# A change to a kernel

A Trainium2 kernel in raw Bass. Each change is traced through the code before it is run; then its result is given, and at the end why.

## The inputs

From the reference program:

~~~python
D_MODEL = 2048
BATCH = 1
SEQ = 256
DEPTH = 1
ML_HEADS = 8
ML_QK_DIM = D_MODEL // 2 // ML_HEADS
ML_V_DIM = D_MODEL // ML_HEADS
ML_QK_WIDTH = ML_HEADS * ML_QK_DIM
ML_WIDTH = ML_HEADS * ML_V_DIM
GATE_SOFTCAP = 15.0
DN_HEADS = 16
DN_HEAD_DIM = D_MODEL // DN_HEADS
DN_WIDTH = DN_HEADS * DN_HEAD_DIM
CONV_WIDTH = 4
CHUNK = 64
NORM_EPS = 1e-6
IN_SIZES = (ML_QK_WIDTH, ML_QK_WIDTH, ML_WIDTH, ML_WIDTH, ML_WIDTH, ML_HEADS, ML_HEADS,
            3 * DN_WIDTH, DN_WIDTH, DN_HEADS, DN_HEADS,
            D_MODEL, D_MODEL)
IN_DIM = sum(IN_SIZES)
OUT_DIM = ML_WIDTH + DN_WIDTH
GRID_W = 64
CTX_LEN = 256
MIX_WIDTH = D_MODEL
DA_HEADS = 8
DA_QK_DIM = 64
DA_V_DIM = 2 * DA_QK_DIM
DA_WIDTH = DA_HEADS * DA_V_DIM
NA_HEADS = 8
NA_HEAD_DIM = 128
NA_WIDTH = NA_HEADS * NA_HEAD_DIM
NA_WIN_ROWS = 8
NA_WIN_COLS = 16
Q_BLOCK = 128
ROPE_BASE = 10000.0
SUBLN_EPS = 1e-5
IN_COLS = 4 * DA_WIDTH + 4 * NA_WIDTH
NA_OFF = 4 * DA_WIDTH
_drawn_inputs = setup_inputs
def setup_inputs(seed=0):
    out = dict(first_inputs(seed))
    for name, value in second_inputs(seed + 1).items():
        if name != "x":
            out[name + "_2"] = value
    return out
def setup_inputs(seed=0):
    import zlib
    import numpy as np
    out = dict(_drawn_inputs(seed))
    spreads = {}
    factors = {'ml_i_bias': 8.0,
     'ml_norm_w': 8.0,
     'dn_norm_w': 4.661,
     'norm_g_2': 8.0,
     'b_mod_2': 4.325,
     'lam_q1_2': 64.0,
     'lam_k1_2': 64.0,
     'lam_q2_2': 6.157,
     'lam_k2_2': 5.509,
     'subln_g_2': 36.472,
     'rpb_2': 8.0,
     'final_g_2': 8.449}
    for name, (base, spread) in spreads.items():
        noise = np.random.default_rng([zlib.crc32(name.encode()), seed]).standard_normal(out[name].shape)
        drawn = base * np.exp(spread * noise) if base else spread * noise
        out[name] = __import__('jax').numpy.asarray(drawn.astype(out[name].dtype))
    for name, factor in factors.items():
        out[name] = (out[name] * factor).astype(out[name].dtype)
    return out
~~~

## The kernel

This version passes the check below. Parts that the changes do not touch are left out, as marked.

~~~python
from collections import namedtuple
from contextlib import ExitStack
import concourse.bass as bass
from concourse import mybir
F32 = mybir.dt.float32
F32R = mybir.dt.float32r
ALU = mybir.AluOpType
ACT = mybir.ActivationFunctionType
AX = mybir.AxisListType.X
T = 256
D = 2048
KT = D // 128
NEG = -1.0e30
KB = 1024
# ... lines 15 to 20 left out
        for kind in range(3):
# ... lines 22 to 41 left out
    for kind, col, mode in (("kaC", 1024, "ch"), ("vaC", 2048, "tok"), ("kbC", 5120, "ch"), ("vbC", 6144, "tok")):
        for m in range(2):
            t.append(Unit(kind, m, "w_in2", 0, col + 512 * m, mode, "u"))
    for kind, col, mode in (("kaX", 1024, "ch"), ("vaX", 2048, "tok"), ("qa", 0, "ch"), ("kbX", 5120, "ch"),
                            ("vbX", 6144, "tok"), ("qb", 4096, "ch"), ("sa", 3072, "tok"), ("sb", 7168, "tok")):
# ... lines 47 to 59 left out
def end(kind, n):
    return LAST[NUMBER[kind, n]]
class Steps:
    def __init__(self, sem, steps):
        self.sem, self.place, self.count = sem, {s: i for i, s in enumerate(steps)}, 0
        assert len(self.place) == len(steps)
    def at(self, step, k=0):
        return self.sem, k * len(self.place) + self.place[step] + 1
    def inc(self, step, k=0):
        self.count += 1
        assert self.at(step, k)[1] == self.count, (step, k, self.count)
        return self.sem, 1
# ... lines 72 to 78 left out
HA = (2, 3, 4, 5, 5, 6, 9, 9)
ML = (2, 6, 8, 10, 18, 25, 30)
H1 = (5, 6, 6, 6, 8, 8, 8, 10, 13, 17, 17, 18)
# ... lines 82 to 90 stand in the diff
        for k in range(count):
            plan[first + int(k / rate)].append(stage)
    def at(stage, first, slots):
        for k in slots:
            plan[first + k].append(stage)
# ... lines 96 to 99 left out
    for n in range(4):
        at(("mask", n), end("qkv", 3 * n + 2), MASK)
        at(("exp", n), end("qkv", 3 * n + 2), EXP)
        at(("quad", n), end("qkv", 3 * n + 2), QUAD if n < 3 else QUAD3)
    for k in range(12):
        at(("cv", k), end("qkv", k), CONVS if k % 3 < 2 else CONVS[:6])
    at("hb", end("dnz", 3), HB)
    for g in range(12):
        for i in range(8):
            steps("mod", 128 + 18 * g + 2 * i, 1)
        steps("mod", 128 + 18 * g + 17, 1)
    steps("mlrow", end("mlk", 0), 1)
# ... lines 112 to 118 stand in the diff
    for n in range(4):
        steps(("yae", n), end("ya", n), 5)
    at("h1", end("ya", 3), H1)
    at("hx", end("ya", 3), HX)
    for k, (kind, m) in enumerate((("kaX", 0), ("kaX", 1), ("qa", 0), ("qa", 1))):
        steps(("rope", k), end(kind, m) + 1, 1)
    at("atta", end("qa", 1), ATTA)
# ... lines 126 to 132 stand in the diff
    for name in PLAN[s]:
        if name in stages:
            next(stages[name], None)
def hybrid_program(nc, A, out):
    with ExitStack() as ctx:
        def sb(name, shape, dt=F32):
            return ctx.enter_context(nc.sbuf_tensor(name, shape, dt))
        def overlay(nbytes, *alts):
            got = {}
            for alt in alts:
                with ExitStack() as st:
                    used = 0
                    for name, shape, dt in alt:
                        got[name] = st.enter_context(nc.sbuf_tensor(name, shape, dt))
                        n = 4
                        for s in shape[1:]:
                            n *= s
                        used += n
                    assert used <= nbytes, (alt, used)
            ctx.enter_context(nc.sbuf_tensor("region_" + alts[0][0][0], [128, nbytes // 4], F32))
            return got
        def pad(n, k):
            return (n, [128, k * 256], F32)
        ident = sb("ident", [128, 128])
        ones = sb("ones", [128, 128])
# ... lines 158 to 172 left out
        modc = sb("modc", [128, 80])
# ... lines 174 to 190 left out
        U = overlay(32 * KB,
                    [("uH", [128, KT, T], F32R), ("uL", [128, KT, T], F32R)],
                    [("kTaX", [128, 8, T], F32), ("vaX", [128, 2, 1024], F32),
# ... lines 194 to 200 stand in the diff
                     ("NB", [128, 32, 32], F32), ("X", [128, 8, 128], F32), ("XT", [128, 8, 128], F32),
                     ("XB", [128, 8, 32], F32), ("TB", [128, 8, 32], F32), ("Y6", [128, 8, 64], F32),
                     ("vt", [128, 2, 4, 128], F32),
                     ("sq0", [128, 4, T], F32), ("OB", [128, 2, D], F32)],
                    [pad("p8", 20), ("wsm", [128, KT, 48], F32), ("wsH", [128, KT, 128], F32R),
                     ("wsL", [128, KT, 128], F32R), ("rw", [128, 12, 256], F32)],
# ... lines 207 to 219 stand in the diff
                     ("kTbC", [128, 8, T], F32), ("vbC", [128, 2, 1024], F32)],
                    [pad("p6", 48), ("OB2", [128, 2, 1024], F32), ("SGb", [128, 2, 1024], F32),
                     ("xhat", [128, 2, D], F32)],
                    [("hfin", [128, 2, D], F32), ("res", [128, 2, D], F32), pad("p7", 32),
                     ("growb", [128, D], F32)])
        Z = overlay(16 * KB,
                    [("W1", [128, 4, 128], F32), ("U1", [128, 4, 128], F32), ("R2", [128, 4, 128], F32),
                     ("U2", [128, 4, 128], F32), ("NTd", [128, 8, 32], F32), ("sq1", [128, 4, T], F32)],
                    [("wm0", [128, 2, 512], F32), ("wm1", [128, 2, 512], F32), ("macc", [128, 2, 512], F32)],
                    [("cin", [128, 2, D], F32)],
# ... lines 230 to 236 stand in the diff
        qk, vv, yth, E, PT, NT, NB = (R[n] for n in ("qk", "vv", "yth", "E", "PT", "NT", "NB"))
        X, XT, XB, TB, Y6, vt, OB = (R[n] for n in ("X", "XT", "XB", "TB", "Y6", "vt", "OB"))
        squares = (R["sq0"], Z["sq1"])
        W1, U1, R2, U2, NTd = (Z[n][:, :, :] for n in ("W1", "U1", "R2", "U2", "NTd"))
        s_junk, wsm, wsH, wsL, rw, xin = (R[n] for n in ("s_junk", "wsm", "wsH", "wsL", "rw", "xin"))
        thb, yacc = R["thb"], R["yacc"]
        qT, kT, vml, hA, mth, mtmp, Em, PTm = (R[n] for n in ("qT", "kT", "vml", "hA", "mth", "mtmp", "Em", "PTm"))
        hres, tha = R["hres"], R["tha"]
        OA, qT2, kTaC, vaC, kTbC, vbC = (R[n] for n in ("OA", "qT2", "kTaC", "vaC", "kTbC", "vbC"))
        OB2, SGb, xhat = R["OB2"], R["SGb"], R["xhat"]
# ... lines 247 to 259 stand in the diff
        x_rows = A["x"].rearrange("b (t p) d -> p (b t) d", p=128)
        out_rows = out.rearrange("b (t p) d -> p (b t) d", p=128)
        rpb = A["rpb_by_offset"]
        mul, add, sub, mx, mn = ALU.mult, ALU.add, ALU.subtract, ALU.max, ALU.min
# ... lines 264 to 267 left out
        def four(bank):
            return bank[:, :].rearrange("p (h c) -> p h c", h=4)
        def half(bank, j):
            return bank[:, 256 * j:256 * j + 256]
        def sem(name):
            return ctx.enter_context(nc.semaphore(name))
        def steps(name, *names):
            return Steps(sem(name), names)
        x_in = [sem(f"x_in{n}") for n in range(4)]
        ident_in, vcol_in, rb_in, wsm_in = (sem(n + "_in") for n in ("ident", "vcol", "rb", "wsm"))
        mask_in, unit_in, perm_in, cos_in, sin_in, nmask_in, lam_in = (
            sem(n + "_in") for n in ("mask", "unit", "perm", "cos", "sin", "nmask", "lam"))
        raw_in = [sem(f"raw_in{b}") for b in range(NR)]
        wm_in = [sem(f"wm_in{b}") for b in range(2)]
        bias_in = [sem(f"bias_in{b}") for b in range(4)]
        cin_in, x2_in, fw_in, fg_in, h1_in = (sem(n + "_in") for n in ("cin", "x2", "fw", "fg", "h1"))
        spilled = [sem(f"spilled{i}") for i in range(2)]
        stored = [sem(f"stored{n}") for n in range(4)]
# ... lines 286 to 290 left out
        slot = steps("slot", "mm")
        tr_pe, tr_act, tr_dve = steps("tr_pe", "t"), steps("tr_act", "h"), steps("tr_dve", "k", "l")
        TU, THB, THA, TCTX, THX, TOA, TOB = 0, 8, 16, 24, 32, 40, 44
        def claim(e, bank, b, freed, *known):
            if bank[b] is not None and bank[b] not in known:
                e.wait_ge(*bank[b])
            bank[b] = freed
        def turn_pe(e, bank, base, src, pairs, *ready):
            for k in range(pairs):
                b = k % 4
                if k == 0:
                    for said in ready:
                        e.wait_ge(*said)
                claim(e, bank, b, tr_dve.at("l", base + k))
                for j in range(2):
                    for i in range(2):
                        t = e.transpose(SB[b][:, 256 * j + 128 * i:256 * j + 128 * i + 128],
                                        src[:, i, 128 * (2 * k + j):128 * (2 * k + j) + 128], ident[:, :])
                t.then_inc(*tr_pe.inc("t", base + k))
                yield
# ... lines 311 to 322 left out
        def turn_dve(e, base, H, L, pairs, scale, shift):
            for k in range(pairs):
                e.wait_ge(*tr_act.at("h", base + k))
                if shift:
                    if k:
                        e.wait_ge(*tr_dve.at("l", base + k - 1))
                    for j in range(2):
                        c = 2 * k + j
                        v = e.tensor_scalar(half(tsc, j), half(SB[k % 4], j), scale(c), shift(c), mul, add)
                    v.then_inc(*tr_dve.inc("k", base + k))
                    e.wait_ge(*tr_dve.at("k", base + k))
                    for j in range(2):
                        c = 2 * k + j
                        v = e.tensor_tensor(L[:, c, :], half(tsc, j), f32(H[:, c, :]), sub)
                    v.then_inc(*tr_dve.inc("l", base + k))
                else:
                    for j, name in enumerate(("k", "l")):
                        c = 2 * k + j
                        e.scalar_tensor_tensor(out=L[:, c, :], in0=half(SB[k % 4], j), scalar=scale(c),
                                               in1=f32(H[:, c, :]), op0=mul, op1=sub).then_inc(*tr_dve.inc(name, base + k))
                yield
# ... lines 344 to 350 left out
        rows_out = sem("rows_out")
# ... lines 352 to 381 left out
        def gates_act(e):
            e.wait_ge(wsm_in, 16)
            e.wait_ge(*zero.at("H"))
            for k in range(2):
                e.activation(spread(wsH, k), dense(wsm, k), ACT.Copy).then_inc(*g_act.inc(f"H{k}"))
# ... lines 387 to 391 left out
            e.activation(rw[BG, GB_, :], SB[0][BG, 0:256], ACT.Copy).then_inc(*g_act.inc("gb"))
            e.wait_ge(*g_act.at("t"))
            e.activation(rw[FG, IP, :], rw[IG, TT, :], ACT.Copy, scale=15.0).then_inc(*g_act.inc("ip"))
# ... lines 395 to 414 left out
        def gates_dve(e):
# ... lines 416 to 435 left out
            e.tensor_scalar(colBe[:, :, :], colBe[:, :, :], 1.0, None, add).then_inc(*g_dve.inc("b1"))
            e.wait_ge(*g_dve.at("b1"))
# ... lines 438 to 620 left out
        def conv_pe(e, bank, r):
            n, kind = divmod(r, 3)
            if kind < 2:
# ... lines 624 to 627 left out
                for b in range(2):
                    claim(e, bank, 2 + b, l2_act.at(f"ln{b}", m))
                    t = e.matmul(SB[2 + b][:, :], ones[:, :], squares[m % 2][:, 2 * b:2 * b + 2, :], start=True, stop=True,
                                 skip_group_check=True)
# ... lines 632 to 644 left out
        def quad_pe(e, bank, n):
# ... lines 646 to 652 left out
            for h in range(4):
# ... lines 654 to 659 left out
                e.matmul(SB[a + 1][:, 0:256], qk[:, 4 + h, 128:256], qk[:, h::4, 128:256], start=True, stop=True,
                         skip_group_check=True).then_inc(*qd_pe.inc(f"k{h}", n))
# ... lines 662 to 679 left out
            for m in range(8):
                c = slice(32 * m, 32 * m + 32)
                for B in range(2):
                    s = slice(64 * B + 32, 64 * B + 64)
                    p = e.matmul(SB[2 + B][64 * B:64 * B + 32, c], Y5[s, m, :], XT[s, m, s], start=True, stop=True,
                                 skip_group_check=True)
                p = e.matmul(SB[2][32:64, c], XT[32:64, m, 32:64], Y5[32:64, m, :], start=True, stop=True,
                             skip_group_check=True)
# ... lines 688 to 707 left out
            for h in range(4):
                m = e.matmul(SB[0][:, 128 * h:128 * h + 128], XT[:, 2 * h, :], vt[:, 0, h, :], start=True, stop=True,
                             skip_group_check=True)
# ... lines 711 to 714 left out
            for h in range(4):
                m = e.matmul(SB[1][:, 128 * h:128 * h + 128], NT[:, h, 128:256], W1[:, h, :], start=True, stop=True,
                             skip_group_check=True)
            m.then_inc(*qd_pe.inc("r", n))
            yield
            e.wait_ge(*qd_dve.at("R", n))
            claim(e, bank, 2, qd_dve.at("U2", n))
            for h in range(4):
                m = e.matmul(SB[2][:, 128 * h:128 * h + 128], XT[:, 2 * h + 1, :], R2[:, h, :], start=True, stop=True,
                             skip_group_check=True)
            m.then_inc(*qd_pe.inc("u", n))
            claim(e, bank, 3, qd_dve.at("o0", n))
            for h in range(4):
                m = e.matmul(SB[3][:, 128 * h:128 * h + 128], PT[:, h, 0:128], U1[:, h, :], start=True, stop=True,
                             skip_group_check=True)
# ... lines 730 to 748 left out
        def quad_act(e, n):
            for i in range(2):
                e.wait_ge(*qd_pe.at(f"tv{i}", n))
                if i == 0 and n:
                    e.wait_ge(*qd_dve.at("R", n - 1))
                e.activation(vt[:, i], SB[1 + i][:, :], ACT.Copy).then_inc(*qd_act.inc(f"vt{i}", n))
# ... lines 755 to 757 left out
            e.wait_ge(*qd_dve.at("p3", n))
# ... lines 759 to 783 left out
            e.activation(Y6[64:128, :, :], SB[0][64:128, :], ACT.Copy).then_inc(*qd_act.inc("y6", n))
# ... lines 785 to 792 left out
            e.activation(W1, four(SB[0]), ACT.Copy).then_inc(*qd_act.inc("W", n))
# ... lines 794 to 809 left out
        def quad_dve(e, n):
# ... lines 811 to 855 left out
            e.tensor_tensor(U1, four(SB[0]), be[0], mul).then_inc(*qd_dve.inc("U", n))
            yield
            e.wait_ge(*qd_pe.at("r", n))
            e.tensor_tensor(R2, four(SB[1]), vt[:, 1], add).then_inc(*qd_dve.inc("R", n))
            yield
            e.wait_ge(*qd_pe.at("u", n))
            e.tensor_tensor(U2[:, :, :], four(SB[2]), be[1], mul).then_inc(*qd_dve.inc("U2", n))
# ... lines 863 to 869 left out
        def decays_pool(e, n):
            e.dma_start(E[:, :, 0:256], rowGd[4 * n:4 * n + 4, :].partition_broadcast(128)).then_inc(rowG_in, 16)
# ... lines 872 to 881 left out
        def quad_pool(e, n):
# ... lines 883 to 903 left out
            if n < 3:
                e.wait_ge(*qd_dve.at("p3", n))
# ... lines 906 to 908 left out
        def dnz_act(e, n, banks):
            if n:
                e.wait_ge(*dz_dve.at("b1", n - 1))
# ... lines 912 to 915 left out
        def dnz_dve(e, n, banks):
            e.wait_ge(*qd_dve.at("o1", n))
            if n:
                e.wait_ge(*dz_dve.at("b1", n - 1))
# ... lines 920 to 929 left out
        def gate_b_act(e, n, banks):
# ... lines 931 to 934 left out
            for i in range(2):
                e.activation(thb[:, i, :], banks[i][:, :], ACT.Tanh, scale=0.5).then_inc(*gb_act.inc(f"t{i}", n))
        def out_b_dve(e, n, banks):
            e.wait_ge(*gb_act.at("t1", n))
            for i in range(2):
# ... lines 940 to 945 stand in the diff
        mv_pe, mv_act, mv_dve = steps("mv_pe", "o"), steps("mv_act", "q0", "q1"), steps("mv_dve", "d0", "d1")
# ... lines 947 to 958 stand in the diff
                    e.wait_ge(*ml_act.at("c", 4 * hf + 3))
                    e.wait_ge(*ml_dve.at("c", 4 * hf + 3))
# ... lines 961 to 976 stand in the diff
                    h = 4 * hf + k
                    claim(e, bank, 0, mq_dve.at("p", h), mq_dve.at("p", h - 1) if k else None)
                    e.matmul(SB[0][:, 0:256], kT[:, h, 0:128], qT[:, h, :], start=True, stop=True, skip_group_check=True)
                    e.matmul(SB[0][:, 256:384], kT[:, h, 128:256], qT[:, h, 128:256], start=True, stop=True,
                             skip_group_check=True).then_inc(*mq_pe.inc("s", h))
                yield
        def maxima_pool(e, h):
# ... lines 984 to 989 stand in the diff
        def mlstm_pool(e, hf):
            for k in range(5):
# ... lines 992 to 1083 left out
        def ml_z_dve(e, n, banks):
            q = MG.index(("mlz", n))
            if n:
                e.wait_ge(*mz_dve.at("b1", n - 1))
# ... lines 1088 to 1119 left out
        def lambda_pe(e, bank):
# ... lines 1121 to 1125 left out
            e.matmul(SB[0][:, 0:1], ones[0:1, :], lamt[:, 5:6], start=True, stop=True,
                     skip_group_check=True).then_inc(*lam_pe.inc("b"))
# ... lines 1128 to 1131 left out
        mod_dve = steps("mod_dve", *[f"{g}.{s}" for g in range(12) for s in
# ... lines 1133 to 1153 left out
        def modulate_dve(e):
            e.wait_ge(*cond_dve.at("s"))
            for g in range(12):
                for i in range(8):
# ... lines 1158 to 1161 left out
                    for k in range(2):
                        for v in range(heads_of(g)):
# ... lines 1164 to 1167 left out
                            else:
                                e.wait_ge(*mod_dve.at(f"{g}.{i}{0}{v}" if k else f"{g}.{i - 1}{1}{v}"))
                                w = e.scalar_tensor_tensor(out=a, in0=src, scalar=s, in1=a, op0=mul, op1=add)
                            w.then_inc(*mod_dve.inc(f"{g}.{i}{k}{v}"))
                    yield
                e.wait_ge(*mod_pe.at("s", g))
                for v in range(heads_of(g)):
                    c = (0, 48)[v] + 4 * g
                    e.tensor_tensor(modc[:, c:c + 4], SB[0][:, 4 * v:4 * v + 4], vcol[:, BM + 4 * g:BM + 4 * g + 4],
                                    add).then_inc(*mod_dve.inc(f"{g}.c{v}"))
# ... lines 1178 to 1199 left out
        def context_pool(e):
            e.wait_ge(*mod_dve.at("11.c0"))
# ... lines 1202 to 1205 left out
            e.dma_start(fw[:, :], A["final_norm_w"].partition_broadcast(128)).then_inc(fw_in, 16)
            yield
        def context_act(e):
# ... lines 1209 to 1218 left out
            e.activation(st[:, 32:34], st[:, 32:34], ACT.Ln, scale=1.0 / D, bias=eps[:, 0:1]).then_inc(*cx_act.inc("ln"))
# ... lines 1220 to 1246 left out
        ga_act = steps("ga_act", "t0", "t1")
# ... lines 1248 to 1375 left out
        def rope_pe(e, bank, k):
# ... lines 1377 to 1381 left out
            for b in range(2):
                claim(e, bank, b, rp_dve.at(f"s{b}", k))
                e.matmul(SB[b][:, :], perm[:, :], kc_part(kind, m, b), start=True, stop=True,
                         skip_group_check=True).then_inc(*rp_pe.inc(f"p{b}", k))
# ... lines 1386 to 1412 left out
        def attend_a_pe(e, bank):
            for n in range(18):
# ... lines 1415 to 1423 left out
                if n >= 2:
# ... lines 1425 to 1427 left out
                    for q in range(4):
                        v = (vaX, vaC)[q // 2][:, q % 2, 128 * h:128 * h + 128]
                        m = e.matmul(SB[3][:, 0:128], aT[:, n % 2, 128 * q:128 * q + 128], v, start=q == 0, stop=q == 3,
                                     skip_group_check=True)
                    m.then_inc(*aa_pe.inc(f"v{n - 2}"))
                if n < 16:
                    h, i = ITEMS[n]
                    for j in range(2):
                        claim(e, bank, j, aa_act.at(f"e{j}.{n}"))
                        for c in range(2):
                            m = e.matmul(half(SB[j], c), qT2[64 * j:64 * j + 64, h, 128 * i:128 * i + 128],
                                         (kTaX, kTaC)[c][64 * j:64 * j + 64, h, :], start=True, stop=True,
                                         skip_group_check=True)
                    m.then_inc(*aa_pe.inc(f"s{n}"))
                yield
        def attend_a_act(e):
            for n in range(18):
                if 1 <= n <= 16:
                    e.wait_ge(*aa_pe.at(f"t{n - 1}"))
                    e.activation(aT[:, (n - 1) % 2, :], SB[2][:, :], ACT.Copy).then_inc(*aa_act.inc(f"aT{n - 1}"))
# ... lines 1448 to 1464 left out
        def attend_a_dve(e):
            e.wait_ge(*lam_dve.at("c"))
            for n in range(18):
                if n >= 2:
                    h, i = ITEMS[n - 2]
                    e.wait_ge(*aa_act.at(f"q{n - 2}"))
                    e.tensor_copy(OA[:, i, 128 * h:128 * h + 128], SB[3][:, 0:128]).then_inc(*aa_dve.inc(f"o{n - 2}"))
                if n < 16:
# ... lines 1473 to 1476 left out
                    e.wait_ge(*aa_dve.at(f"m1.{n}"))
# ... lines 1478 to 1494 left out
        ab_pe = steps("ab_pe", *attention_names(16, ("s",), ("t",), ("v",)))
# ... lines 1496 to 1513 left out
        def attend_b_pe(e, bank):
            for n in range(18):
                if n == 0:
                    e.wait_ge(*kc_act.at("c", KC["qb", 1]))
                    e.wait_ge(*kc_dve.at("c", KC["qb", 1]))
                if 1 <= n <= 16:
# ... lines 1520 to 1524 left out
                    m.then_inc(*ab_pe.inc(f"t{n - 1}"))
                if n >= 2:
# ... lines 1527 to 1529 left out
                    for q in range(4):
                        v = (vbX, vbC)[q // 2][:, q % 2, 128 * h:128 * h + 128]
                        m = e.matmul(SB[3][:, 0:128], aT[:, n % 2, 128 * q:128 * q + 128], v, start=q == 0, stop=q == 3,
                                     skip_group_check=True)
                    m.then_inc(*ab_pe.inc(f"v{n - 2}"))
                if n < 16:
# ... lines 1536 to 1540 left out
                    m.then_inc(*ab_pe.inc(f"s{n}"))
                yield
        def attend_b_act(e):
            for n in range(18):
                if 1 <= n <= 16:
                    e.wait_ge(*ab_pe.at(f"t{n - 1}"))
                    e.activation(aT[:, (n - 1) % 2, :], SB[2][:, :], ACT.Copy).then_inc(*ab_act.inc(f"aT{n - 1}"))
                if n >= 2:
                    h, i = ITEMS[n - 2]
                    e.wait_ge(*ab_pe.at(f"v{n - 2}"))
# ... lines 1551 to 1559 left out
        def attend_b_dve(e):
            e.wait_ge(nmask_in, 16)
            for n in range(18):
                if n < 16:
# ... lines 1564 to 1569 left out
                    e.wait_ge(*ab_pe.at(f"s{n}"))
# ... lines 1571 to 1580 left out
        sa_dve, sb_dve = steps("sa_dve", "a0", "a1", "b0", "b1"), steps("sb_dve", "a0", "a1")
        ob_dve = steps("ob_dve", "x0", "x1")
        def silu_a_act(e, n, banks):
            if n:
                e.wait_ge(*sa_dve.at("b1", n - 1))
# ... lines 1586 to 1589 left out
        def silu_a_dve(e, n, banks):
            e.wait_ge(*(sa_dve.at("b1", n - 1) if n else aa_dve.at("n1")))
            for i in range(2):
                e.wait_ge(*sg_act.at(f"t{i}", n))
                e.scalar_tensor_tensor(out=SGb[:, i, 512:1024], in0=SGb[:, i, 0:512], scalar=1.0, in1=banks[i][:, :],
                                       op0=add, op1=mul).then_inc(*sa_dve.inc(f"a{i}", n))
            for i in range(2):
                s = OA[:, i, 512 * n:512 * n + 512]
                e.wait_ge(*sa_dve.at(f"a{i}", n))
                e.scalar_tensor_tensor(out=s, in0=SGb[:, i, 512:1024], scalar=0.5 * 0.8, in1=s, op0=mul,
                                       op1=mul).then_inc(*sa_dve.inc(f"b{i}", n))
        def silu_b_act(e, n, banks):
            if n == 0:
                e.wait_ge(*sa_dve.at("b1", 1))
# ... lines 1604 to 1612 left out
        def silu_b_pool(e):
            e.wait_ge(*slot.at("mm", end("sb", 1)))
# ... lines 1615 to 1617 left out
        def sub_col(c):
            return col(SUB)
        def one_col(c):
            return ones[:, 0:1]
        def gated_b_dve(e):
            e.wait_ge(*ab_act.at("o15"))
            e.wait_ge(*sb_dve.at("a1", 1))
            for i in range(2):
                e.scalar_tensor_tensor(out=OB2[:, i, :], in0=SGb[:, i, :], scalar=0.5, in1=OB2[:, i, :], op0=mul,
                                       op1=mul).then_inc(*ob_dve.inc(f"x{i}"))
            yield
            yield from turn_dve(e, TOB, obH, obL, 4, one_col, None)
# ... lines 1630 to 1632 left out
        def gated_b_pe(e, bank):
            yield
            yield from turn_pe(e, bank, TOB, OB2, 4, ob_dve.at("x1"))
        def gated_b_pool(e):
# ... lines 1637 to 1663 stand in the diff
        fin_dve = steps("fin_dve", "ss", "var", "inv", "w2", "wv", "w3", "rstd", "y0", "y1")
        def out_act(e, n, banks):
            s = slice(512 * n, 512 * n + 512)
            if n == 3:
                e.activation(st[:, 62:63], eps[:, 0:1], ACT.Sqrt).then_inc(*fin_act.inc("warm"))
            for i in range(2):
# ... lines 1670 to 1684 stand in the diff
                out_scale_dve(e, n)
        def out_scale_dve(e, n):
            s = slice(512 * n, 512 * n + 512)
            for i in range(2):
                e.wait_ge(*of_act.at(f"q{i}", n))
                e.tensor_tensor(res[:, i, s], res[:, i, s], fg[:, s], mul).then_inc(*fm_dve.inc(f"m{i}", n))
        def last_act(e):
# ... lines 1692 to 1694 left out
            e.wait_ge(*fm_dve.at("m1", 3))
            for j in range(2):
                r = res[:, 0, 1024 * j:1024 * j + 1024]
                e.activation(r, r, ACT.Copy, scale=st[:, 60:61]).then_inc(*fin_act.inc(f"y{j}"))
                e.wait_ge(*fin_act.at(f"y{j}"))
                e.dma_start(out_rows[:, 0, 1024 * j:1024 * j + 1024], r).then_inc(stored[j], 16)
        def last_dve(e):
# ... lines 1702 to 1705 left out
            e.tensor_scalar(rs[:, 0:2], st[:, 60:62], 1.0 / D, 1e-6, mul, add).then_inc(*fin_dve.inc("var"))
# ... lines 1707 to 1712 left out
        def split_act(e, s):
# ... lines 1714 to 1716 left out
            e.activation(WH[s % NH][:, :, :], raw[s % NR][:, :, :], ACT.Copy).then_inc(*wh.inc("WH", s))
# ... lines 1718 to 1747 left out
        def product_pe(e, s):
# ... lines 1749 to 1758 left out
            for k in range(2):
                H, L, c = moving(unit, 2 * i + k)
                for n, (x, w) in enumerate(((H, WH[h]), (L, WH[h]), (H, WL[h]))):
                    first, last = i == 0 and k == 0 and n == 0, i == 7 and k == 1 and n == 2
                    if unit.mode == "tok":
                        for j in range(2):
                            m = e.matmul(banks[j][:, :], x[:, c, 128 * j:128 * j + 128], w[:, k, :], start=first, stop=last,
                                         skip_group_check=True)
# ... lines 1767 to 1826 left out
        def _(e):
# ... lines 1828 to 1839 left out
            for j in range(2):
                e.wait_ge(*fin_dve.at(f"y{j}"))
                e.dma_start(out_rows[:, 1, 1024 * j:1024 * j + 1024],
                            res[:, 1, 1024 * j:1024 * j + 1024]).then_inc(stored[2 + j], 16)
# ... lines 1844 to 1846 left out
        def _(e):
            e.dma_start(ident[:, :], A["c_ident"]).then_inc(ident_in, 16)
# ... lines 1849 to 1853 left out
            stages = {"u": turn_act(e, TU, uH, 8, lambda c: col(NW + c), None), "gates": gates_act(e),
# ... lines 1855 to 1859 left out
                      "oa": turn_act(e, TOA, oaH, 4, sub_col, None), "ob": gated_b_act(e)}
# ... lines 1861 to 1875 left out
        def _(e):
            e.memset(ones[:, :], 1.0).then_inc(*init.inc("ones"))
# ... lines 1878 to 1882 left out
            stages = {"u": turn_dve(e, TU, uH, uL, 8, lambda c: col(NW + c), None), "gates": gates_dve(e),
                      "cond": condition_dve(e), "hb": turn_dve(e, THB, hH, hL, 8, lambda c: col(DNW), None),
                      "ha": turn_dve(e, THA, hH, hL, 8, lambda c: col(MLW + c), None), "lam": lambda_dve(e),
# ... lines 1886 to 1892 stand in the diff
            stages.update({("yae", n): out_a_dve(e, n) for n in range(4)})
            stages.update({("rope", k): rope_dve(e, k) for k in range(4)})
            take_turns(stages, -1)
# ... lines 1896 to 1902 left out
        def _(e):
# ... lines 1904 to 1907 left out
                                    (sinT[:, :], "c_sin", sin_in), (nmask[:, :], "c_nmask", nmask_in),
                                    (lamr[:, :, :], "c_lam", lam_in)):
                e.dma_start(dst, A[name]).then_inc(done, 16)
# ... lines 1911 to 1917 stand in the diff
            stages.update({("quad", n): quad_pool(e, n) for n in range(4)})
            stages.update({("mask", n): exponents_pool(e, n) for n in range(4)})
            take_turns(stages, -1)
            for s in range(NS):
                if s == end("ga", 0):
                    gate_a_pool(e)
                if s == end("sb", 1):
# ... lines 1925 to 1927 left out
        def _(e):
            bank = [None] * 4
            e.wait_ge(ident_in, 16)
            stages = {"u": turn_pe(e, bank, TU, xin, 8, nx_dve.at("x0"), nx_act.at("x1")), "gates": gates_pe(e, bank),
                      "hb": turn_pe(e, bank, THB, OB, 8, dz_dve.at("b1", 3)),
                      "ha": turn_pe(e, bank, THA, hA, 8, mz_dve.at("b1", 3)), "lam": lambda_pe(e, bank),
# ... lines 1934 to 1941 stand in the diff
            stages.update({("rope", k): rope_pe(e, bank, k) for k in range(4)})
            take_turns(stages, -1)
# ... lines 1944 to 1946 left out
def _constants(np):
    f = np.float32
    ident = np.eye(128, dtype=f)
# ... lines 1950 to 1963 left out
    c0 = np.clip(j - 8, 0, 48)[:, None]
    k = np.arange(64)[None, :]
    nmask = np.where((k >= c0) & (k < c0 + 16), f(0), f(NEG)).astype(f)
    return dict(c_ident=ident, c_mask0=mask0, c_unit=unit, c_perm=perm, c_cos=cosT, c_sin=sinT, c_nmask=nmask)
# ... lines 1968 to 2001 left out
~~~

## The check

Each version is built for the chip and then run in the instruction-level simulator with its race detector on. The run must end, and the outputs must be finite and agree with the reference within bounds. A version can fail by a data race, a semaphore race, a deadlock, NaN or inf, wrong values, a read of memory that it has not written, or a refusal by the build. The simulator fills memory that was never written with NaN and refuses most reads of bytes that still belong to an earlier tile.

## Change 1, to the kernel above

~~~diff
--- before.py
+++ after.py
@@ -82,9 +82,9 @@
 HX = (24, 26, 27, 29, 34, 36, 39, 41, 51)
 ATTA = (2, 4, 7, 10, 12, 14, 16, 18, 20, 22, 25, 30, 32, 34, 36, 39, 41, 43, 47)
 ATTB = (1, 2, 5, 6, 7, 8, 11, 14, 15, 16, 19, 20, 22, 25, 27, 29, 30, 33)
+LAM = (10, 12, 15, 19)
 OA_ = (2, 5, 9, 12)
 OB_ = (0, 2, 3, 4, 5)
-ROW = (7, 8, 9, 11)
 def timetable():
     plan = {s: [] for s in range(-1, NS)}
     def steps(stage, first, count, rate=1.0):
@@ -112,7 +112,7 @@
     for half in range(2):
         at(("ml", half), end("mlv", 2 * half + 1), ML)
     at("ha", end("mlz", 3), HA)
-    steps("lam", end("mlz", 3) + 10, 4)
+    at("lam", end("mlz", 3), LAM)
     steps("ctx", end("ga", 3), 1)
     steps("ctx", end("ga", 3) + 6, 3)
     steps("ctx", end("ga", 3) + 9, 9)
@@ -126,7 +126,7 @@
     at("attb", end("qb", 1), ATTB)
     at("oa", end("sa", 1), OA_)
     at("ob", end("sb", 1), OB_)
-    at("row", end("sb", 1), ROW)
+    at("row", 0, (end("ga", 3) + 2, end("qb", 1) + 30))
     return plan
 PLAN = timetable()
 def take_turns(stages, s):
@@ -194,7 +194,7 @@
                      ("kTbX", [128, 8, T], F32), ("vbX", [128, 2, 1024], F32)],
                     [("oaH", [128, 8, T], F32R), ("oaL", [128, 8, T], F32R),
                      ("obH", [128, 8, T], F32R), ("obL", [128, 8, T], F32R)])
-        R = overlay(80 * KB,
+        R = overlay(80 * KB + 64,
                     [("qk", [128, 8, T], F32), ("vv", [128, 4, T], F32),
                      ("yth", [128, 2, 4, T], F32),
                      ("E", [128, 4, 384], F32), ("PT", [128, 4, 384], F32), ("NT", [128, 4, 512], F32),
@@ -207,13 +207,13 @@
                     [pad("p9", 31), ("s_junk", [128, D], F32)],
                     [pad("p1", 64), ("xin", [128, 2, D], F32)],
                     [("hH", [128, KT, T], F32R), ("hL", [128, KT, T], F32R), pad("p2", 16),
-                     ("thb", [128, 2, 512], F32), ("tmp", [128, 2, 512], F32), pad("p3", 8),
+                     ("thb", [128, 2, 512], F32), ("tmp", [128, 2, 512], F32), pad("p3", 8), ("p3b", [128, 16], F32),
                      ("yacc", [128, 2, D], F32)],
-                    [("qT", [128, 8, T], F32), ("kT", [128, 8, T], F32), ("vml", [128, 2, D], F32),
+                    [("qT", [128, 8, T], F32), ("kT", [128, 8, T], F32), ("vml", [128, 2, 8, 257], F32),
                      ("hA", [128, 2, D], F32),
                      ("mth", [128, 2, 512], F32), ("mtmp", [128, 2, 512], F32),
                      ("Em", [128, 2, 384], F32), ("PTm", [128, 2, 384], F32)],
-                    [pad("p4", 32), ("hres", [128, 2, D], F32),
+                    [pad("p4", 32), ("hres", [128, 2, D], F32), ("p4b", [128, 16], F32),
                      ("tha", [128, 2, D], F32)],
                     [pad("p5", 32), ("OA", [128, 2, 1024], F32), ("qT2", [128, 8, T], F32),
                      ("kTaC", [128, 8, T], F32), ("vaC", [128, 2, 1024], F32),
@@ -230,7 +230,7 @@
                     [("fw", [128, D], F32)],
                     [("E1", [128, 512], F32), ("E2", [128, 512], F32), ("att", [128, 2, 512], F32),
                      ("aT", [128, 2, 512], F32), ("bias", [128, 4, 256], F32)],
-                    [("fg", [128, D], F32), ("gmat", [128, 2, 128], F32)])
+                    [("fg", [128, D], F32)])
         uH, uL, hH, hL = U["uH"], U["uL"], R["hH"], R["hL"]
         oaH, oaL, obH, obL = (U[n] for n in ("oaH", "oaL", "obH", "obL"))
         kTaX, vaX, kTbX, vbX = (U[n] for n in ("kTaX", "vaX", "kTbX", "vbX"))
@@ -247,13 +247,14 @@
         hfin, res, growb = R["hfin"], R["res"], R["growb"]
         wmr, macc, cin, fw = (Z["wm0"], Z["wm1"]), Z["macc"], Z["cin"], Z["fw"]
         E1, E2, att, aT, bias = (Z[n] for n in ("E1", "E2", "att", "aT", "bias"))
-        fg, gmat = Z["fg"], Z["gmat"]
+        fg = Z["fg"]
         zth = yth[:, 0, :, :].rearrange("p (a b) t -> p a (b t)", a=2)
         ztmp = yth[:, 1, :, :].rearrange("p (a b) t -> p a (b t)", a=2)
         GB = [ctx.enter_context(nc.psum_tensor(f"GB{i}", [128, 512], F32)) for i in range(4)]
         SB = [ctx.enter_context(nc.psum_tensor(f"SB{i}", [128, 512], F32)) for i in range(4)]
         h1d = nc.dram_tensor("h1_spill", [128, 2, D], F32).ap()
         rowGd = nc.dram_tensor("decay_rows", [16, 256], F32).ap()
+        growd = nc.dram_tensor("gate_row", [D], F32).ap()
         rowMd = nc.dram_tensor("maximum_rows", [8, 256], F32).ap()
         weights = {n: A[k].rearrange("a (kt p) c -> p (a kt) c", p=128) for n, k in (
             ("w_in", "w_in"), ("w_out", "w_out"), ("w_in2", "w_in_2"), ("w_out2", "w_out_2"), ("w_mod", "w_mod_2"))}
@@ -940,6 +941,7 @@
                 e.scalar_tensor_tensor(out=yacc[:, i, 512 * n:512 * n + 512], in0=thb[:, i, :], scalar=1.0,
                                        in1=banks[i][:, :], op0=add, op1=mul).then_inc(*yb_dve.inc(f"y{i}", n))
         ml_act, ml_dve = steps("ml_act", "c"), steps("ml_dve", "c")
+        ones_pool = steps("ones_pool", "v")
         ML = {(kind, m): k for k, (kind, m) in enumerate(
             (u.kind, u.n) for u in UNITS if u.kind in ("mlq", "mlk", "mlv"))}
         mq_pe, mq_act, mq_dve = steps("mq_pe", "s"), steps("mq_act", "x"), steps("mq_dve", "ea", "e", "p")
@@ -947,12 +949,14 @@
         mn_act, mn_dve = steps("mn_act", "ln", "rs"), steps("mn_dve", "ab", "mx", "inv", "s1", "s2", "x", "h0", "h1")
         def ml_to(kind, m, j):
             if kind == "mlv":
-                return vml[:, j, 512 * m:512 * m + 512]
+                return vml[:, j, 2 * m:2 * m + 2, 0:256]
             return (qT if kind == "mlq" else kT)[:, 4 * m + 2 * j:4 * m + 2 * j + 2, :]
         def ml_copy_act(e, kind, m, banks):
-            e.activation(ml_to(kind, m, 0), banks[0][:, :], ACT.Copy).then_inc(*ml_act.inc("c", ML[kind, m]))
+            e.activation(ml_to(kind, m, 0), banks[0][:, :].rearrange("p (h c) -> p h c", h=2),
+                         ACT.Copy).then_inc(*ml_act.inc("c", ML[kind, m]))
         def ml_copy_dve(e, kind, m, banks):
-            e.tensor_copy(ml_to(kind, m, 1), banks[1][:, :]).then_inc(*ml_dve.inc("c", ML[kind, m]))
+            e.tensor_copy(ml_to(kind, m, 1), banks[1][:, :].rearrange("p (h c) -> p h c", h=2),
+                          ).then_inc(*ml_dve.inc("c", ML[kind, m]))
         def ml_pe(e, bank, hf):
             for k in range(5):
                 if k == 0:
@@ -961,16 +965,15 @@
                 if k:
                     h = 4 * hf + k - 1
                     p = PTm[:, h % 2]
-                    v = [vml[:, i, 256 * h:256 * h + 256] for i in range(2)]
+                    v = [vml[:, i, h, :] for i in range(2)]
+                    if h == 0:
+                        e.wait_ge(*ones_pool.at("v"))
                     e.wait_ge(*mq_dve.at("p", h))
                     claim(e, bank, 2, mv_dve.at("d0", h))
                     claim(e, bank, 3, mv_dve.at("d1", h))
-                    for o, l, r, a, b in ((SB[2][:, 0:256], p[:, 0:128], v[0], True, True),
-                                          (SB[2][:, 256:257], p[:, 0:128], ones[:, 0:1], True, True),
-                                          (SB[3][:, 0:256], p[:, 128:256], v[0], True, False),
-                                          (SB[3][:, 0:256], p[:, 256:384], v[1], False, True),
-                                          (SB[3][:, 256:257], p[:, 128:256], ones[:, 0:1], True, False),
-                                          (SB[3][:, 256:257], p[:, 256:384], ones[:, 0:1], False, True)):
+                    for o, l, r, a, b in ((SB[2][:, 0:257], p[:, 0:128], v[0], True, True),
+                                          (SB[3][:, 0:257], p[:, 128:256], v[0], True, False),
+                                          (SB[3][:, 0:257], p[:, 256:384], v[1], False, True)):
                         m = e.matmul(o, l, r, start=a, stop=b, skip_group_check=True)
                     m.then_inc(*mv_pe.inc("o", h))
                 if k < 4:
@@ -984,6 +987,7 @@
             e.dma_start(Em[:, h % 2, 0:256], rowMd[h:h + 1, :].partition_broadcast(128)).then_inc(rowM_in[h % 2], 16)
         def first_maxima_pool(e):
             e.wait_ge(*yb_dve.at("y1", 3))
+            e.memset(vml[:, :, :, 256:257], 1.0).then_inc(*ones_pool.inc("v"))
             for h in range(2):
                 maxima_pool(e, h)
             yield
@@ -1637,27 +1641,15 @@
             e.wait_ge(*ab_act.at("o15"))
             e.dma_start(fg[:, :], A["final_g_2"].partition_broadcast(128)).then_inc(fg_in, 16)
             yield
-        rw_pe = steps("rw_pe", "g")
-        rw_dve = steps("rw_dve", "m0", "m1", "m2", "m3", "c")
-        def row_pe(e, bank):
-            for b in range(4):
-                claim(e, bank, b, rw_dve.at("c", b))
-                for q in range(4):
-                    e.wait_ge(*rw_dve.at(f"m{q}", b))
-                    e.matmul(SB[b][:, 128 * q:128 * q + 128], gmat[:, q % 2, :], ident[:, :], start=True, stop=True,
-                             skip_group_check=True).then_inc(*rw_pe.inc("g", 4 * b + q))
-                yield
-        def row_dve(e):
-            for b in range(4):
-                for q in range(4):
-                    c = 4 * b + q
-                    if c >= 2:
-                        e.wait_ge(*rw_pe.at("g", c - 2))
-                    e.tensor_scalar(gmat[:, c % 2, :], ones[:, :], modc[:, 32 + c:33 + c], None,
-                                    mul).then_inc(*rw_dve.inc(f"m{q}", b))
-                e.wait_ge(*rw_pe.at("g", 4 * b + 3))
-                e.tensor_copy(growb[:, 512 * b:512 * b + 512], SB[b][:, :]).then_inc(*rw_dve.inc("c", b))
-                yield
+        row_out, row_in = sem("row_out"), sem("row_in")
+        def row_pool(e):
+            e.wait_ge(*mod_dve.at("11.c0"))
+            e.dma_start(growd.rearrange("(p c) -> p c", p=128), modc[:, 32:48]).then_inc(row_out, 16)
+            yield
+            e.wait_ge(row_out, 16)
+            e.wait_ge(*ab_pe.at("s15"))
+            e.dma_start(growb[:, :], growd.partition_broadcast(128)).then_inc(row_in, 16)
+            yield
         of_act, of_dve = steps("of_act", "q0", "q1"), steps("of_dve", "a0", "b0", "a1", "b1")
         fm_dve = steps("fm_dve", "m0", "m1")
         fin_act = steps("fin_act", "warm", "sqrt", "y0", "y1")
@@ -1670,15 +1662,17 @@
                 e.wait_ge(*of_dve.at(f"b{i}", n))
                 e.activation(hres[:, i, s], res[:, i, s], ACT.Square,
                              accum_out=st[:, 52 + 4 * i + n:53 + 4 * i + n]).then_inc(*of_act.inc(f"q{i}", n))
+        grow = growb[:, :].rearrange("q (p c) -> q c p", c=16)
         def out_dve(e, n, banks):
             s = slice(512 * n, 512 * n + 512)
             if n == 0:
-                e.wait_ge(*rw_dve.at("c", 3))
+                e.wait_ge(row_in, 16)
                 e.wait_ge(h1_in, 16)
                 e.wait_ge(fg_in, 16)
             e.wait_ge(*slot.at("mm", end("out", n)))
             for i in range(2):
-                e.tensor_tensor(res[:, i, s], banks[i][:, :], growb[:, s], mul).then_inc(*of_dve.inc(f"a{i}", n))
+                e.tensor_tensor(res[:, i, s].rearrange("p (c k) -> p c k", c=4), four(banks[i]), grow[:, 4 * n:4 * n + 4, :],
+                                mul).then_inc(*of_dve.inc(f"a{i}", n))
                 e.wait_ge(*of_dve.at(f"a{i}", n))
                 e.tensor_tensor(res[:, i, s], res[:, i, s], hfin[:, i, s], add).then_inc(*of_dve.inc(f"b{i}", n))
             if n < 3:
@@ -1886,7 +1880,7 @@
                       "mod": modulate_dve(e), "ctx": context_dve(e), "h1": h1_norm_dve(e),
                       "hx": turn_dve(e, THX, hH, hL, 8, sc1_col, shift_col),
                       "atta": attend_a_dve(e), "attb": attend_b_dve(e),
-                      "oa": turn_dve(e, TOA, oaH, oaL, 4, sub_col, None), "ob": gated_b_dve(e), "row": row_dve(e)}
+                      "oa": turn_dve(e, TOA, oaH, oaL, 4, sub_col, None), "ob": gated_b_dve(e)}
             stages.update({("cv", r): conv_dve(e, r) for r in range(12)})
             stages.update({("quad", n): quad_dve(e, n) for n in range(4)})
             stages.update({("ml", hf): mlstm_dve(e, hf) for hf in range(2)})
@@ -1911,7 +1905,7 @@
             e.wait_ge(*nx_act.at("s3"))
             e.memset(f32(wsL[:, :, :]), 0.0).then_inc(*zero.inc("L"))
             stages = {"mod": modulate_pool(e), "ctx": context_pool(e), "h1": h1_spill_pool(e), "attb": attend_b_pool(e),
-                      "ob": gated_b_pool(e), "mlrow": first_maxima_pool(e)}
+                      "ob": gated_b_pool(e), "mlrow": first_maxima_pool(e), "row": row_pool(e)}
             stages["gates"] = gates_pool(e)
             stages.update({("cv", r): conv_pool(e, r) for r in range(12)})
             stages.update({("ml", hf): mlstm_pool(e, hf) for hf in range(2)})
@@ -1934,8 +1928,7 @@
                       "mod": modulate_pe(e, bank), "ctx": context_pe(e, bank),
                       "hx": turn_pe(e, bank, THX, xhat, 8, h1_dve.at("x1")),
                       "atta": attend_a_pe(e, bank), "attb": attend_b_pe(e, bank),
-                      "oa": turn_pe(e, bank, TOA, OA, 4, sa_dve.at("b1", 1)), "ob": gated_b_pe(e, bank),
-                      "row": row_pe(e, bank)}
+                      "oa": turn_pe(e, bank, TOA, OA, 4, sa_dve.at("b1", 1)), "ob": gated_b_pe(e, bank)}
             stages.update({("cv", r): conv_pe(e, bank, r) for r in range(12)})
             stages.update({("quad", n): quad_pe(e, bank, n) for n in range(4)})
             stages.update({("ml", hf): ml_pe(e, bank, hf) for hf in range(2)})
~~~

### Trace

1. Hunks in order.
- `LAM` (10, 12, 15, 19) replaces four consecutive lambda slots; `ROW` goes, and `row` gets slots `end("ga", 3) + 2` and `end("qb", 1) + 30`.
- Region R grows by 64 bytes; `p3b` and `p4b` shift `yacc` and `tha`.
- `vml` becomes [128, 2, 8, 257], which shifts `hA`, `mth`, `mtmp`, `Em`, `PTm`.
- `gmat` goes from Z; DRAM tensor `growd` appears.
- `ml_to` and both copies use [128, 2, 256] views; `ones_pool` is a new semaphore.
- `ml_pe` does three matmuls of 257 columns for six; Pool memsets column 256.
- `row_pe` and `row_dve` go; `row_pool` with `row_out`, `row_in` comes.
- `out_dve` reads `growb` through `grow`; the stage tables follow.

2. Sizes. `vml` takes 2·8·257·4 = 16448 bytes. Its alternative: 8192 + 8192 + 16448 + 16384 + 4096 + 4096 + 3072 + 3072 = 63552, under 81984. The `yacc` alternative: 16384·2 + 16384 + 4096 + 4096 + 8192 + 64 + 16384 = 81984, exactly the limit of `assert used <= nbytes`. The `tha` alternative is 65600. The whole SBUF total cannot be formed from printed lines; growth is 64 bytes.

3. Do the shifts create new overlaps? `vml` is at 16384..32832, `hA` 32832..49216, `hres` 32768..49152, `tha` 49216..65600, `yacc` 65600..81984. `hA`, `tha` and `yacc` remain mutually disjoint, which explains both pads. Among the new contacts:
- `vml` tail with `hres[:, 0, 0:16]`: `hres` already shared bytes with `hA`, which follows from the `vml` products.
- `hA` tail with `thb` at 49152: `thb` is last read for `yb_dve` `y1`,3, and Pool's `e.wait_ge(*yb_dve.at("y1", 3))` precedes the maxima DMAs from which `hA` is made.
- `tha` tail with `xhat[:, 0, 0:16]`: h1 begins at `end("ya", 3)` + 5, after the five `yae` steps at 0 to 4. The waits inside h1 are left out.
- `yacc[:, 0]` tail with `xhat[:, 1]`: again an older buffer against h1's output, so the same left-out lines decide.
The printed order favours all four.

4. Column of ones. Pool: `e.memset(vml[:, :, :, 256:257], 1.0).then_inc(*ones_pool.inc("v"))`, after `yb_dve` `y1`,3. Those bytes lie in `hL` (16384..32768), read by the yb products; `y1`,3 comes from DVE reading the finished banks, so those matmuls are complete. The last column's tail is in old `NT`, finished with the quads. Copies write only `0:256`, so the bytes are disjoint from the memset. The PE waits `ones_pool.at("v")` = 1 at h = 0, and the count stays 1 for h = 1..7. One increment, no clear: no ambiguity.

5. Copies by hand. mlv m = 0, j = 0: out `vml[:, 0, 0:2, 0:256]`, in bank viewed `p (h c)`, h = 2: both [128, 2, 256]. m = 3 gives heads 6 and 7. mlq m = 1, j = 1: `qT[:, 6:8, :]`, also [128, 2, 256]. Every head's 256 columns are filled, under the name `vml[:, i, h, :]` that the PE reads. The waits on mlv copies lie among unchanged or left-out lines of `ml_pe`; `wait mq_dve p` remains.

6. Accumulation. Bank 2 receives one matmul, start and stop, columns 0:257. Bank 3 receives start with v[0], then accumulation with v[1], over the same 257 columns. The Trainium skill's PSUM page says a starting matmul clears the bits of the whole bank and quadrants; now only one start touches bank 3 per head, so the second matmul adds on all 257. 1028 bytes fit the 2 KiB bank, and 257 is below 512 moving columns. Column 256 is the same row sum the `ones` matmuls gave. h = 7 follows the same path with `PTm[:, 1]`.

7. Lambda slots: could wider spacing make PE and DVE wait on each other over SB[0]? Mod's summing slots are 128 + 18g + 17: 307, 325, 343. The unit table is left out, so the step of `end("mlz", 3)` is not certain. If dnz ends just before 128 and 24 units of 8 steps follow, it is 319, and lambda runs at 329, 331, 334, 338, between 325 and 343. `HA` ends at slot 9. The number of slots is still four. No collision appears, but this rests on the inferred table.

8. Row, first half. `modc[:, 32:48]` is written by DVE groups 8 (32:36) to 11 (44:48); `mod_dve` `11.c0` follows all of them. `context_pool` waits on the same value at `end("ga", 3)`, two slots earlier, so Pool gains no new blocking. `growd[16p + c]` = `modc[p, 32 + c]`; `row_out` reaches 16 only when this DMA has landed, and it has no other user. The second DMA waits for it before reading DRAM, as the DMA page of the Trainium skill demands of dependent transfers.

9. Row, second half: what lies under `growb`? hfin 16 KiB, res 16, pad 32: 64..72 KiB. That is `kTbC` in the attention alternative (32 + 8·4 = 64 KiB). It is read by score matmuls only; value matmuls read `vbC` at 72..80. `ab_pe.at("s15")` follows the last score, and matmuls complete in program order. Writes of `kTbC` precede those reads through `kc_act` and `kc_dve`. `OB2` and `SGb` end at 64 KiB, and `xhat` was turned long before.

10. Does Pool's wait on `s15` starve the PE? Score 15 is at `ATTB[15]` = 27 and the row slot is 30. Pool has by then run its attb entries at 0..16 (slots through 30; attb is planned before row) and its earlier per-step work. Item 15's banks need items 14 and earlier freed. Of the attb entries, only entry 17 at slot 33 remains behind the wait. The body of `attend_b_pool` is left out, but a load needed by item 14 coming that late would disagree with four bias buffers.

11. Values of `grow`. `grow[q, c, p]` = `growb[q, 16p + c]` = `modc[p, 32 + c]`. The removed product with `ident` gave column 512b + 128q + k = `modc[k, 32 + 4b + q]`. New, n = 0: c 0..3; n = 2: 8..11; n = 3: 12..15; each view [128, 4, 128] matches `four(banks[i])` and `res`. One PSUM and one SBUF input, later dims stepping 1 and 16 inside the partition row: legal for VectorE.

12. Waits that left. `rw_dve.at("c", 3)` only announced `growb`; `row_in` 16 takes its place, with `h1_in` and `fg_in` still waited. `res` overlaps old `hL`, covered by `slot.at("mm", end("out", n))`. The SB claims of `row_pe` came after ob, and no later printed PE stage claims SB. `gmat` has no printed reader left.

13. Weighing: no fault is established. The riskiest new access is the broadcast DMA into `growb` over `kTbC` while attention B still drains, and `e.wait_ge(*ab_pe.at("s15"))` closes it. What stays open is the left-out h1 code against shifted `tha` and `yacc`, the lambda slots against the unseen unit table, and the SBUF total. The forecast is a pass.

Verdict before the run: it passes the check (chance of passing: 87 in 100).

### Result

The version passed the check. It also gave the right result on a Trainium2 chip.

## Why change 1 passed

A near version failed with a data race:

~~~text
RaceCondition: Single-core race (core 0)
READ(hA) without proper synchronization with prior op WRITE(tha) which is Activation instruction #690, but this READ is only synchronized with Activation instructions through #685.
Prior Instruction I-2849 : ACT Activation wait:S[slot]>=328 out=[dt.float32@tha_set:[[4096, 128], [1, 512]]] in=[dt.float32@GB0_set:[[512, 128], [1, 512]], 0, 0.5, 0] func=ActivationFunctionType.Tanh  update:S[ga_act]++1
[cut]
~~~

From that version to this one:

~~~diff
--- before.py
+++ after.py
@@ -195,5 +195,5 @@
                     [("oaH", [128, 8, T], F32R), ("oaL", [128, 8, T], F32R),
                      ("obH", [128, 8, T], F32R), ("obL", [128, 8, T], F32R)])
-        R = overlay(80 * KB,
+        R = overlay(80 * KB + 64,
                     [("qk", [128, 8, T], F32), ("vv", [128, 4, T], F32),
                      ("yth", [128, 2, 4, T], F32),
@@ -208,5 +208,5 @@
                     [pad("p1", 64), ("xin", [128, 2, D], F32)],
                     [("hH", [128, KT, T], F32R), ("hL", [128, KT, T], F32R), pad("p2", 16),
-                     ("thb", [128, 2, 512], F32), ("tmp", [128, 2, 512], F32), pad("p3", 8),
+                     ("thb", [128, 2, 512], F32), ("tmp", [128, 2, 512], F32), pad("p3", 8), ("p3b", [128, 16], F32),
                      ("yacc", [128, 2, D], F32)],
                     [("qT", [128, 8, T], F32), ("kT", [128, 8, T], F32), ("vml", [128, 2, 8, 257], F32),
@@ -214,5 +214,5 @@
                      ("mth", [128, 2, 512], F32), ("mtmp", [128, 2, 512], F32),
                      ("Em", [128, 2, 384], F32), ("PTm", [128, 2, 384], F32)],
-                    [pad("p4", 32), ("hres", [128, 2, D], F32),
+                    [pad("p4", 32), ("hres", [128, 2, D], F32), ("p4b", [128, 16], F32),
                      ("tha", [128, 2, D], F32)],
                     [pad("p5", 32), ("OA", [128, 2, 1024], F32), ("qT2", [128, 8, T], F32),
~~~

The easiest place to break is the 64 bytes by which `("vml", [128, 2, 8, 257], F32)` exceeds its old size. `hA` moves to bytes 32832..49216 of R. Without padding, `tha` starts at 49152, so `tha[:, 0, 0:16]` lies on `hA[:, 1, 2032:2048]`.

The near version's message names these two: `READ(hA)` is not ordered after the `WRITE(tha)` by a Tanh that waited `S[slot]>=328` and bumped `ga_act`. That write covers 512 columns from the start of `tha`. By `Steps.at`, 328 means step 327, likely `end("ga", 0)`. The reader is cut off; likely it is the last `turn_pe` pair, whose columns 1792..2047 include the tail and whose `HA` slot is 9. If `end("mlz", 3)` is 319, that is step 328, after the Tanh's trigger.

`("p4b", [128, 16], F32)` keeps this right: it starts `tha` at 49216, where `hA` ends. `tha` then ends at 65600, so `p3b` moves `yacc` there, and `80 * KB + 64` holds the resulting 81984 bytes. In the original kernel the smaller `vml` ended `hA` at 49152, so the buffers were already disjoint. The rule is from the code and message: in this SBUF overlay, bytes written under one name and used under another need an ordering wait, and separate bytes need none.

The trace in hindsight. Step 3 decided it: it placed `hA` at 32832..49216 and `tha` at 49216..65600 and named both pads as what keeps `hA`, `tha` and `yacc` disjoint. Step 13 ranked `growb` over `kTbC` as riskiest instead, which the near run does not bear on.

Step 10 is false in "Score 15 is at `ATTB[15]` = 27": entry 15 is 29 and entry 14 is 27. The row slot 30 still follows it, so the conclusion stands.

Step 7 guessed 319; the message's 328, with 8 steps per unit, fits that. Steps 3, 7 and 10 rested on left-out code: the h1 stages, the unit table, `attend_b_pool`. The pass settles those doubts and the SBUF total for the check.

To carry over. When a buffer grows inside one alternative of an overlay, recompute the byte offsets of every later buffer in it, and check each new contact with the other alternatives for either an ordering wait or padding that keeps the bytes apart.
